# A change to a kernel

A Trainium2 kernel in Tile for eight cores. Each change is traced through the code before it is run; then its result is given, and at the end why.

## The inputs

From the reference program:

~~~python
D_MODEL = 1024
BATCH = 1
SEQ = 256
DEPTH = 1
HEAD_DIM = 64
N_HEADS_SB = 8
N_HEADS_MOBA = 8
D_SB = N_HEADS_SB * HEAD_DIM
D_MOBA = N_HEADS_MOBA * HEAD_DIM
SB_Q_BLOCK = 128
MOBA_BLOCK = 256
MOBA_TOPK = 3
MOBA_Q_CHUNK = 16
REL_BUCKETS = 32
REL_MAX_DIST = 128
N_EXPERTS = 32
TOP_K = 4
D_EXPERT = D_MODEL
SWIGLU_LIMIT = 7.0
SWIGLU_ALPHA = 1.702
RMS_EPS = 1e-6
IN_SPLIT_POINTS = (D_SB, 2 * D_SB, 3 * D_SB, 3 * D_SB + D_MOBA, 3 * D_SB + 2 * D_MOBA, 3 * D_SB + 3 * D_MOBA, 3 * D_SB + 3 * D_MOBA + D_MODEL)
D_IN_PROJ = 3 * D_SB + 3 * D_MOBA + 2 * D_MODEL
kernel_name = "hybrid_stickbreak_moba_moe_block"
_gather_blocks = jax.vmap(jax.vmap(lambda blk, idx: blk[idx]))
_drawn_inputs = setup_float32
def setup_float32(seed: int = 0) -> dict:
    key = jax.random.key(0)
    ks = jax.random.split(key, 15)
    f32 = jnp.float32
    nrm = lambda k, shape, s: jax.random.normal(k, shape, f32) * s
    return {
        "x": nrm(ks[0], (BATCH, SEQ, D_MODEL), 1.0),
        "norm_mix_g": 1.0 + nrm(ks[1], (DEPTH, D_MODEL), 0.02),
        "w_in": nrm(ks[2], (DEPTH, D_MODEL, D_IN_PROJ), D_MODEL ** -0.5),
        "w_proj_sb": nrm(ks[3], (DEPTH, D_SB, D_MODEL), D_SB ** -0.5),
        "w_proj_moba": nrm(ks[4], (DEPTH, D_MOBA, D_MODEL), D_MOBA ** -0.5),
        "w_out": nrm(ks[5], (DEPTH, D_MODEL, D_MODEL), D_MODEL ** -0.5),
        "rel_bias": nrm(ks[6], (REL_BUCKETS, N_HEADS_MOBA), 0.5),
        "norm_ffn_g": 1.0 + nrm(ks[7], (DEPTH, D_MODEL), 0.02),
        "w_router": nrm(ks[8], (DEPTH, D_MODEL, N_EXPERTS), D_MODEL ** -0.5),
        "b_router": nrm(ks[9], (DEPTH, N_EXPERTS), 0.01),
        "w_gate_up": nrm(ks[10], (DEPTH, N_EXPERTS, D_MODEL, 2 * D_EXPERT), D_MODEL ** -0.5),
        "b_gate_up": nrm(ks[11], (DEPTH, N_EXPERTS, 2 * D_EXPERT), 0.02),
        "w_down": nrm(ks[12], (DEPTH, N_EXPERTS, D_EXPERT, D_MODEL), D_EXPERT ** -0.5),
        "b_down": nrm(ks[13], (DEPTH, N_EXPERTS, D_MODEL), 0.02),
        "norm_final_g": 1.0 + nrm(ks[14], (D_MODEL,), 0.02),
    }
def setup_float32(seed=0):
    import zlib
    import numpy as np
    out = dict(_drawn_inputs(seed))
    spreads = {}
    factors = {'b_gate_up': 5.383, 'b_down': 6.134, 'norm_final_g': 2.876}
    for name, (base, spread) in spreads.items():
        noise = np.random.default_rng([zlib.crc32(name.encode()), seed]).standard_normal(out[name].shape)
        drawn = base * np.exp(spread * noise) if base else spread * noise
        out[name] = __import__('jax').numpy.asarray(drawn.astype(out[name].dtype))
    for name, factor in factors.items():
        out[name] = (out[name] * factor).astype(out[name].dtype)
    return out
def setup_inputs():
    return {k: jnp.asarray(v).astype(jnp.bfloat16) for k, v in setup_float32(0).items()}
~~~

## The kernel

This version passes the check below. Parts that the changes do not touch are left out, as marked.

~~~python
import math
import numpy as np
import ml_dtypes
import concourse.bass as bass
from concourse import mybir
from concourse.kernels.custom_comms.mesh import tile_mesh_einops_device
BF = mybir.dt.bfloat16
F32 = mybir.dt.float32
I32 = mybir.dt.int32
A = mybir.AluOpType
AF = mybir.ActivationFunctionType
AX = mybir.AxisListType
G8 = [list(range(8))]
C8 = ("core_a", "core_b", "hbm")
NEG = -1.0e30
NW = 32
CAP = 64
DEPTH = 3
HPT = BF
def input_shard_spec():
    return {
        "w_gate_up": (None, C8, None, None),
        "b_gate_up": (None, C8, None),
        "w_down": (None, C8, None, None),
        "b_down": (None, C8, None),
        "w_proj_sb": (None, None, C8),
        "w_proj_moba": (None, None, C8),
        "w_out": (None, C8, None),
        "rel_bias": (None, C8),
    }
def _buckets():
    n = np.arange(256)
    nf = np.maximum(n, 1).astype(np.float32)
    large = 16 + (np.log(nf / np.float32(16)) / np.float32(math.log(8)) * np.float32(16)).astype(np.int32)
    large = np.minimum(large, 31)
    return np.where(n < 16, n, large)
def _consts():
    i = np.arange(128)
    ident = np.eye(128, dtype=np.float32)
    iota = np.broadcast_to(np.arange(1, CAP + 1, dtype=np.float32)[None, :], (128, CAP))
    m = np.arange(32)
    rsum = np.concatenate([((i[:, None] % 16) * 2 + a == m[None, :]) for a in range(2)], axis=1).astype(np.float32)
    cb = np.concatenate([ident, iota, rsum], axis=1).astype(ml_dtypes.bfloat16)
    oh = np.zeros((33, 384), np.float32)
    b = _buckets()
    for j in range(256):
        oh[b[255 - j], j] = 1.0
    oh[32, 256:] = NEG
    return cb, oh.astype(ml_dtypes.bfloat16)
def overflow(tc, ps, sb, ins, big, hall, gov, bgu, sel, ident, ovt, acc0):
    nc = tc.nc
    hT = sb.tile([128, 8, 256], BF, name="o_hT", tag="B4")
    acc = [sb.tile([128, 1024], F32, name="o_acc", tag=t) for t in ("C4", "F4")]
    ge = sb.tile([128, 2], F32, name="o_ge")
    w = big[:, 2048:4096].rearrange("p (k g c) -> p k g c", k=8, g=2)
    wd = big[:, 4096:5120]
    for a in range(2):
        nc.vector.memset(acc[a][:], 0.0)
    for k in range(8):
        t = ps.tile([128, 256], BF, name="o_t", tag="hpu", bufs=2)
        for a in range(2):
            nc.tensor.transpose(t[:, a * 128:(a + 1) * 128], hall[:, a, k * 128:(k + 1) * 128], ident)
        nc.vector.tensor_copy(hT[:, k, :], t[:])
    gu = ins["w_gate_up"][0].rearrange("e (k p) c -> p e k c", p=128)
    dn = ins["w_down"][0]
    def add(y):
        for a in range(2):
            for u in range(2):
                o = acc[a][:, u * 512:(u + 1) * 512]
                nc.vector.scalar_tensor_tensor(out=o, in0=y[2 * a + u][:], scalar=ge[:, a:a + 1], in1=o, op0=A.mult, op1=A.add)
    def ytiles():
        return [ps.tile([128, 512], F32, name="o_y", tag=t, bufs=n) for t, n in (("y20", 1), ("y21", 1), ("hpu", 2), ("hpu", 2))]
    with tc.For_i(0, 4) as e:
        rows = sb.tile([128, 128], BF, name="o_r", tag="tb")
        nc.vector.tensor_copy(ge[:], gov[:, :, bass.ds(e, 1)].rearrange("p a e -> p (a e)"))
        nc.vector.tensor_copy(rows[:], sel[:, bass.ds(e, 1), :].rearrange("p e c -> p (e c)"))
        with tc.For_i(0, 8) as f:
            for g in range(2):
                nc.scalar.dma_start(out=w[:, :, g, :], in_=gu[:, bass.ds(e, 1), :, bass.ds(f * 128 + g * 1024, 128)].rearrange("p e k c -> p (e k) c"))
            nc.scalar.dma_start(out=wd, in_=dn[bass.ds(e, 1), bass.ds(f * 128, 128), :].rearrange("e p c -> (e p) c"))
            bg = sb.tile([128, 2, 128], BF, name="o_bg", tag="toep")
            for g in range(2):
                nc.vector.tensor_copy(bg[:, g, :], bgu[:, bass.ds(f * 128 + g * 1024, 128)])
            p = ps.tile([128, 2, 256], F32, name="o_p", tag="hpg", bufs=2)
            for g in range(2):
                nc.tensor.matmul(p[:, g, :], lhsT=bg[:, g, :], rhs=rows[:].unsqueeze(1).broadcast_to([128, 2, 128]), start=g == 0, stop=False, skip_group_check=True)
                for k in range(8):
                    nc.tensor.matmul(p[:, g, :], lhsT=w[:, k, g, :], rhs=hT[:, k, :], start=False, stop=k == 7, skip_group_check=True)
            g5 = sb.tile([128, 256], F32, name="o_g", tag="E2")
            uu = sb.tile([128, 256], F32, name="o_u", tag="uu")
            th = sb.tile([128, 256], F32, name="o_h", tag="th")
            ac = sb.tile([128, 256], BF, name="o_a", tag="qT")
            nc.vector.tensor_scalar(out=g5[:], in0=p[:, 0, :], scalar1=7.0, scalar2=0.5, op0=A.min, op1=A.mult)
            nc.scalar.activation(th[:], g5[:], AF.Tanh, scale=1.702)
            nc.vector.tensor_scalar(out=uu[:], in0=p[:, 1, :], scalar1=7.0, scalar2=-7.0, op0=A.min, op1=A.max)
            nc.vector.scalar_tensor_tensor(out=uu[:], in0=uu[:], scalar=1.0, in1=g5[:], op0=A.add, op1=A.mult)
            nc.vector.scalar_tensor_tensor(out=ac[:], in0=th[:], scalar=1.0, in1=uu[:], op0=A.add, op1=A.mult)
            y = ytiles()
            for a in range(2):
                for u in range(2):
                    nc.tensor.matmul(y[2 * a + u][:], lhsT=ac[:, a * 128:(a + 1) * 128], rhs=wd[:, u * 512:(u + 1) * 512], start=True, stop=True)
            add(y)
    for a in range(2):
        nc.vector.tensor_copy(ovt[:, a, :], acc[a][:])
        nc.tensor.matmul(acc0[a][:], lhsT=ident, rhs=ovt[:, a, 0:512], start=False, stop=False, skip_group_check=True)
def kernel(tc, ins, outs):
    nc = tc.nc
    out = outs[0]
    cb_np, oh_np = _consts()
    cb_d = nc.inline_tensor(cb_np, name="cb_const")
    oh_d = nc.inline_tensor(oh_np, name="oh_const")
    pid = nc.partition_id()
    w_in = ins["w_in"]
    x = ins["x"]
    with tc.sbuf_pool(name="wpool", bufs=NW) as wpool, tc.sbuf_pool(name="main", bufs=1) as sb:
        xs = sb.tile([128, 2, 1024], BF, name="xs", tag="A4")
        wi = sb.tile([128, 8, 640], BF, name="wi", tag="D10")
        cb = sb.tile([128, 256], BF, name="cb")
        grm = sb.tile([8, 128], BF, name="grm")
        grf = sb.tile([8, 128], BF, name="grf")
        gm = sb.tile([128, 8], F32, name="gm")
        gf = sb.tile([128, 8], F32, name="gf")
        rb = sb.tile([33, 1], BF, name="rb")
        oh = sb.tile([33, 384], BF, name="oh")
        wv = w_in[0].rearrange("(k p) c -> p k c", p=128)
        def wi_load(eng, src, dst, n=64):
            eng.dma_start(out=wi[:, :, dst:dst + n], in_=wv[:, :, bass.ds(pid * n + src, n)])
        nc.vector.memset(rb[:], 1.0)
        nc.sync.dma_start(out=xs[:, 0, :], in_=x[0, 0:128, :])
        nc.scalar.dma_start(out=cb[:], in_=cb_d[:, :])
        nc.gpsimd.dma_start(out=grm[:], in_=ins["norm_mix_g"][0].rearrange("(k p) -> k p", p=128))
        nc.sync.dma_start(out=xs[:, 1, :], in_=x[0, 128:256, :])
        nc.gpsimd.dma_start(out=rb[0:32, :], in_=ins["rel_bias"][:, :])
        nc.gpsimd.dma_start(out=oh[:], in_=oh_d[:, :])
        wp = sb.tile([128, 2, 4, 128], BF, name="wp", tag="wp2")
        nc.scalar.dma_start(out=wp[:, 0], in_=ins["w_proj_sb"][0].rearrange("(p j) c -> p j c", j=4))
        wi_load(nc.sync, 0, 0)
        wi_load(nc.sync, 1536, 64)
        wi_load(nc.sync, 512, 128)
        wi_load(nc.sync, 2048, 192)
        wi_load(nc.sync, 1024, 256)
        wi_load(nc.sync, 2560, 320)
        wi_load(nc.sync, 3072, 384, 128)
        wi_load(nc.sync, 4096, 512, 128)
        ident = cb[:, 0:128]
        iota = cb[:, 128:192]
        rsum = cb[:, 192:256].rearrange("p (a m) -> p a m", a=2)
        der = sb.tile([128, 6, 128], BF, name="der")
        nones, ones, zmask, tris, ntri, flip = (der[:, n, :] for n in range(6))
        identf = sb.tile([128, 128], F32, name="identf")
        bo = sb.tile([128, 4, 32], F32, name="bo")
        bo1 = sb.tile([128, 32], F32, name="bo1")
        nc.vector.memset(nones, -1.0)
        nc.vector.memset(ones, 1.0)
        def derived():
            nc.gpsimd.affine_select(out=ntri, in_=nones, pattern=[[-1, 128]], base=0, channel_multiplier=1, compare_op=A.is_ge, fill=0.0)
            nc.gpsimd.affine_select(out=flip, in_=ones, pattern=[[1, 128]], base=-127, channel_multiplier=1, compare_op=A.is_equal, fill=0.0)
            nc.gpsimd.tensor_scalar(out=zmask, in0=ntri, scalar1=-NEG, scalar2=None, op0=A.mult)
            nc.gpsimd.tensor_scalar(out=tris, in0=ntri, scalar1=1.0, scalar2=None, op0=A.add)
            nc.gpsimd.tensor_copy(identf[:], ident)
            nc.vector.tensor_reduce(out=bo1[:], in_=ident.rearrange("p (v t) -> p t v", v=4), axis=AX.X, op=A.add)
            nc.vector.tensor_scalar(out=bo[:], in0=bo1[:].unsqueeze(1).broadcast_to([128, 4, 32]), scalar1=1.0 / 1024, scalar2=None, op0=A.mult)
        wo = sb.tile([128, 1024], BF, name="wo", tag="wo2")
        wr = sb.tile([128, 8, 32], BF, name="wr")
        xo = sb.tile([128, 256], BF, name="xo")
        gqs = {}
        gfb = sb.tile([128, 256], BF, name="gfb")
        gn32 = sb.tile([32, 1024], BF, name="gn32")
        brb = sb.tile([32, 32], BF, name="brb")
        bgu = sb.tile([128, 2048], BF, name="bgu")
        bdn = sb.tile([128, 1024], BF, name="bdn")
        def late_loads():
            nc.sync.dma_start(out=wp[:, 1], in_=ins["w_proj_moba"][0].rearrange("(p j) c -> p j c", j=4))
            nc.sync.dma_start(out=wo[:], in_=ins["w_out"][0])
        def late_pool_loads():
            nc.gpsimd.memset(bgu[:], 0.0)
            nc.gpsimd.memset(bdn[:], 0.0)
            nc.gpsimd.dma_start(out=grf[:], in_=ins["norm_ffn_g"][0].rearrange("(k p) -> k p", p=128))
            nc.gpsimd.dma_start(out=wr[:], in_=ins["w_router"][0].rearrange("(k p) e -> p k e", p=128))
            nc.gpsimd.dma_start(out=xo[:], in_=x[0, bass.ds(pid * 32, 32)].rearrange("t (v f) -> v t f", v=4))
            gq = gqs[0] = sb.tile([4, 512], BF, name="gq", tag="dg")
            nc.gpsimd.dma_start(out=gq[:, 0:256], in_=ins["norm_ffn_g"][0].rearrange("(v f) -> v f", v=4))
            nc.gpsimd.dma_start(out=gq[:, 256:512], in_=ins["norm_final_g"][:].rearrange("(v f) -> v f", v=4))
            nc.gpsimd.dma_start(out=brb[:], in_=ins["b_router"][0:1, :].broadcast_to([32, 32]))
            nc.gpsimd.dma_start(out=bgu[0:4, :], in_=ins["b_gate_up"][0])
            nc.gpsimd.dma_start(out=bdn[0:4, :], in_=ins["b_down"][0])
        wch = {}
        stream = []
        def wload(key, src, shape):
            t = wpool.tile(shape, BF, name="wt", tag="w")
            n = 2 if len(wch) < 20 else 1
            w = shape[-1] // n
            for i in range(n):
                d = nc.sync.dma_start(out=t[..., i * w:(i + 1) * w], in_=src[..., i * w:(i + 1) * w])
                back = DEPTH + (len(wch) < 23) + 2 * (shape[-1] == 256)
                if len(stream) >= back:
                    tc.add_manual_dep(d.ins, stream[-back].ins.name, mybir.DependencyInfo(mybir.DependencyClass.Sync, mybir.DependencyReason.DATA))
                stream.append(d)
            wch[key] = t
        def load_gu(e):
            gu = ins["w_gate_up"][0, e].rearrange("(k p) c -> p k c", p=128)
            for k in range(8):
                wload(("g", e, k), gu[:, k, :], [128, 2048])
        def load_dn(e):
            dn = ins["w_down"][0, e].rearrange("(k p) c -> p k c", p=128)
            for u in range(2):
                for f4 in range(2):
                    wload(("d", e, u, f4), dn[:, 4 * f4:4 * f4 + 4, u * 512:(u + 1) * 512], [128, 4, 512])
        def load_dn23():
            dn = ins["w_down"][0].rearrange("e (k p) c -> e p k c", p=128)
            for v in range(4):
                for i, (f0, f1) in enumerate(((0, 6), (6, 8)) if v == 3 else ((0, 8),)):
                    for e in (2, 3):
                        wload(("d", e, v, i), dn[e, :, f0:f1, v * 256:(v + 1) * 256], [128, f1 - f0, 256])
# ... lines 215 to 217 left out
        tiny = sb.tile([1, 8], F32, name="tiny")
        nc.vector.memset(tiny[:], 0.0)
        nc.scalar.activation(tiny[:, 0:1], tiny[:, 1:2], AF.Softplus)
        onesf = sb.tile([128, 128], F32, name="onesf")
        nc.vector.memset(onesf[:], 1.0)
        ep = sb.tile([128, 1], F32, name="ep")
        nc.vector.memset(ep[:], 256e-6)
        epp = sb.tile([1, 1], F32, name="epp")
        nc.vector.memset(epp[:], 1.0)
        mh = sb.tile([128, 2], F32, name="mh")
        nc.vector.memset(mh[:], -0.5)
        ovt = sb.tile([128, 2, 1024], BF, name="ovt")
        vz = sb.tile([128, 2, 2, 2, 128], BF, name="vz")
        nc.gpsimd.memset(vz[:], 0.0)
        gTb = sb.tile([128, 256], BF, name="gTb")
        nc.gpsimd.memset(ovt[:], 0.0)
        nc.gpsimd.memset(gTb[:], 0.0)
        yall = sb.tile([128, 2, 4, 256], BF, name="yall", tag="B4")
        hx = sb.tile([128, 2048], BF, name="hx", tag="F4")
        hall = sb.tile([128, 2, 1024], BF, name="hall", tag="A4")
        gall = sb.tile([128, 2, 32], F32, name="gall")
        with tc.psum_pool(name="psA", bufs=8) as ps, tc.collective(replica_groups=G8, shared_outs=[yall[:], hx[:], hall[:], gall[:]], sems=4) as cc:
            def pst(n, dt=F32, p=128):
                return ps.tile([p, n], dt, name="pt", tag="ps")
            xnT = sb.tile([128, 8, 256], BF, name="xnT", tag="C4")
            sq = sb.tile([128, 1024], BF, name="sq", tag="sq")
            ss = sb.tile([128, 2], F32, name="ss")
            rx = sb.tile([128, 2], F32, name="rx")
            for a in range(2):
                nc.scalar.activation(sq[:], xs[:, a, :], AF.Square, scale=1.0 / 32, accum_out=ss[:, a:a + 1])
            g_t = pst(8, BF)
            nc.tensor.transpose(g_t[:], grm[:], ident[0:8, 0:8])
            nc.vector.tensor_copy(gm[:], g_t[:])
            for a in range(2):
                for k4 in range(2):
                    tp = pst(512, BF)
                    for k in range(4):
                        nc.tensor.transpose(tp[:, k * 128:(k + 1) * 128], xs[:, a, (k4 * 4 + k) * 128:(k4 * 4 + k + 1) * 128], ident)
                    nc.vector.tensor_tensor(out=xnT[:, k4 * 4:k4 * 4 + 4, a * 128:(a + 1) * 128], in0=tp[:].rearrange("p (k t) -> p k t", k=4), in1=gm[:, k4 * 4:k4 * 4 + 4].unsqueeze(2).broadcast_to([128, 4, 128]), op=A.mult)
            nc.gpsimd.tensor_scalar(out=ss[:], in0=ss[:], scalar1=1e-6, scalar2=None, op0=A.add)
            powx = nc.gpsimd.tensor_tensor(out=rx[:], in0=ss[:], in1=mh[:], op=A.pow)
            dg = sb.tile([128, 256], F32, name="dg", tag="dg")
            for a in range(2):
                nc.vector.tensor_scalar(out=dg[:, a * 128:(a + 1) * 128], in0=ident, scalar1=rx[:, a:a + 1], scalar2=None, op0=A.mult)
            tb_ps = pst(512)
            nc.tensor.matmul(tb_ps[0:1, 0:384], lhsT=rb[:], rhs=oh[:], start=True, stop=True)
            tb = sb.tile([1, 384], BF, name="tb")
            nc.vector.tensor_copy(tb[:], tb_ps[0:1, 0:384])
            toep = sb.tile([128, 256], BF, name="toep")
            row = tb[0:1, 0:1]
            tsrc = bass.AP(tensor=row.tensor, offset=row.offset, ap=[list(row.ap[0]), [1, 128], [1, 256]])
            tload = nc.gpsimd.dma_start(out=toep[:], in_=tsrc)
            derived()
            with tc.issue_after(tload.ins):
                late_pool_loads()
            q_ps, k_ps = pst(256), pst(256)
            v_ps = pst(256)
            for k in range(8):
                nc.tensor.matmul(q_ps[:], lhsT=wi[:, k, 0:128], rhs=xnT[:, k, :], start=k == 0, stop=k == 7)
            rb_ps = pst(256)
            nc.tensor.matmul(rb_ps[:], lhsT=onesf[:], rhs=dg[:], start=True, stop=True)
            rB = sb.tile([128, 256], F32, name="rB")
# ... lines 280 to 282 left out
            qT = sb.tile([128, 256], BF, name="qT")
            kT = sb.tile([128, 256], BF, name="kT")
# ... lines 285 to 300 left out
            def vd(n, a, m):
                return vz[:, n, a, m, :].rearrange("p (q m j) -> p m q j", m=2, j=4)[:, m]
# ... lines 303 to 307 left out
            sp = sb.tile([128, 384], BF, name="sp")
            spf = sb.tile([128, 384], F32, name="spf", tag="spf")
            spl = sb.tile([128, 384], BF, name="spl")
# ... lines 311 to 321 left out
            mx = sb.tile([128, 2], F32, name="mx")
            sm = sb.tile([128, 2], F32, name="sm")
            pr = sb.tile([128, 384], BF, name="pr")
# ... lines 325 to 328 left out
            at = sb.tile([128, 384], BF, name="at")
            nc.scalar.activation(at[:], z_ps[:, 0:384], AF.Exp)
            atl = sb.tile([128, 384], BF, name="atl")
            nc.scalar.activation(spf[:], z_ps[:, 0:384], AF.Exp)
            nc.vector.tensor_tensor(out=atl[:], in0=spf[:], in1=at[:], op=A.subtract)
            nc.vector.reciprocal(sm[:], sm[:])
            for a, (lo, hi) in enumerate(rng):
                nc.vector.tensor_scalar(out=pr[:, lo:hi], in0=pr[:, lo:hi], scalar1=sm[:, a:a + 1], scalar2=None, op0=A.mult)
            pT_ps = pst(384, BF)
            for i in range(3):
                nc.tensor.transpose(pT_ps[:, i * 128:(i + 1) * 128], pr[:, i * 128:(i + 1) * 128], ident)
            pT = sb.tile([128, 384], BF, name="pT")
            nc.vector.tensor_copy(pT[:], pT_ps[:])
            y_ps = pst(256)
            for n, (v_, a_) in enumerate(((0, at), (1, at), (0, atl))):
                nc.tensor.matmul(y_ps[:], lhsT=vz[:, v_, 0, 0, :], rhs=a_[:, 0:256], start=n == 0, stop=False, skip_group_check=True)
# ... lines 345 to 348 left out
            yT = sb.tile([128, 256], BF, name="yT", tag="yT")
            nc.vector.tensor_copy(yT[:], y_ps[:])
            inc = cc.remote_dma_broadcast_einops(yall[:].rearrange("p m j f -> p (m j) f"), yT[:], remote_sem=cc.sems[0], repeat="R (q x) f -> S (R q) x f", sizes={"q": 16, "x": 8})
            cc.wait_inc(cc.sems[0], inc, acquire=[yall[:]])
            g_ps = pst(512)
            for m in range(2):
                for k in range(8):
                    nc.tensor.matmul(g_ps[:, m * 256:(m + 1) * 256], lhsT=wi[:, k, 384 + m * 128:512 + m * 128], rhs=xnT[:, k, :], start=k == 0, stop=k == 7)
            ge = sb.tile([128, 512], F32, name="ge", tag="E2")
            nc.vector.tensor_tensor(out=ge[:].rearrange("p (m t) -> p m t", m=2), in0=g_ps[:].rearrange("p (m t) -> p m t", m=2), in1=rB[:].unsqueeze(1).broadcast_to([128, 2, 256]), op=A.mult)
            nc.scalar.activation(ge[:], ge[:], AF.Tanh, scale=0.5)
            m_ps = pst(256)
            m2_ps = pst(256)
            for m, o_ in enumerate((m_ps, m2_ps)):
                for j in range(4):
                    nc.tensor.matmul(o_[:], lhsT=wp[:, m, j, :], rhs=yall[:, m, j, :], start=j == 0, stop=j == 3)
            mg = sb.tile([128, 256], F32, name="mg", tag="spf")
            mg2 = sb.tile([128, 256], F32, name="mg2")
            mT = sb.tile([128, 256], BF, name="mT")
            nc.vector.scalar_tensor_tensor(out=mg[:], in0=ge[:, 0:256], scalar=1.0, in1=m_ps[:], op0=A.add, op1=A.mult)
            nc.vector.scalar_tensor_tensor(out=mg2[:], in0=ge[:, 256:512], scalar=1.0, in1=m2_ps[:], op0=A.add, op1=A.mult)
            mL = sb.tile([128, 256], BF, name="mL")
            nc.vector.tensor_tensor(out=mg[:], in0=mg[:], in1=mg2[:], op=A.add)
            nc.scalar.copy(mT[:], mg[:])
            nc.vector.tensor_tensor(out=mL[:], in0=mg[:], in1=mT[:], op=A.subtract)
            hp = sb.tile([128, 4, 2, 256], HPT, name="hp", tag="C4")
            for hh in range(2):
                for a in range(2):
                    o_ps = pst(512)
                    nc.tensor.matmul(o_ps[:], lhsT=mT[:, a:a + 255:2], rhs=wo[:, hh * 512:(hh + 1) * 512], start=True, stop=False)
                    nc.tensor.matmul(o_ps[:], lhsT=mL[:, a:a + 255:2], rhs=wo[:, hh * 512:(hh + 1) * 512], start=False, stop=True)
                    if a == 0:
                        nc.vector.tensor_copy(hp[:, 2 * hh:2 * hh + 2, a, :], o_ps[:].rearrange("p (v f) -> p v f", v=2))
                    else:
                        nc.scalar.copy(hp[:, 2 * hh:2 * hh + 2, a, :], o_ps[:].rearrange("p (v f) -> p v f", v=2))
            inc = cc.remote_dma_broadcast_einops(hx[:], hp[:].rearrange("p v a f -> p (v a f)"), remote_sem=cc.sems[1], rearrange="R (S p) f -> S (R p) f", sizes={"p": 16})
            selv = sb.tile([4, 128], BF, name="selv", tag="tb")
            nc.vector.tensor_copy(selv[:].rearrange("p (v t) -> p v t", v=4), ident[0:4, 0:4].unsqueeze(2).broadcast_to([4, 4, 32]))
            gb_ps = pst(256)
            nc.tensor.matmul(gb_ps[:], lhsT=selv[:], rhs=gqs[0][:, 0:256], start=True, stop=True)
            nc.scalar.copy(gfb[:], gb_ps[:])
            for u in range(2):
                gn_ps = pst(512)
                for i in range(2):
                    v = 2 * u + i
                    nc.tensor.matmul(gn_ps[0:32, i * 256:(i + 1) * 256], lhsT=selv[:, v * 32:(v + 1) * 32], rhs=gqs[0][:, 256:512], start=i == 0, stop=i == 1, skip_group_check=True)
                nc.scalar.copy(gn32[:, u * 512:(u + 1) * 512], gn_ps[0:32, :])
            cc.wait_inc(cc.sems[1], inc, acquire=[hx[:]])
            hr_ps = pst(256)
            for v in range(4):
                for a in range(2):
                    nc.tensor.matmul(hr_ps[v * 32:(v + 1) * 32, :], lhsT=rsum[:, a, :], rhs=hx[:, v * 512 + a * 256:v * 512 + a * 256 + 256], start=a == 0, stop=a == 1, tile_position=(0, v * 32), skip_group_check=True)
            gf_t = pst(8, BF)
            nc.tensor.transpose(gf_t[:], grf[:], ident[0:8, 0:8])
            nc.vector.tensor_copy(gf[:], gf_t[:])
            wrf = sb.tile([128, 8, 32], F32, name="wrf", tag="dg")
            nc.gpsimd.tensor_tensor(out=wrf[:], in0=wr[:], in1=gf[:].unsqueeze(2).broadcast_to([128, 8, 32]), op=A.mult)
            h = sb.tile([128, 256], F32, name="h")
            nc.vector.scalar_tensor_tensor(out=h[:], in0=hr_ps[:], scalar=0.5, in1=xo[:], op0=A.mult, op1=A.add)
            ssh = sb.tile([128, 1], F32, name="ssh")
            nc.scalar.activation(sq[:, 0:256], h[:], AF.Square, accum_out=ssh[:])
            hT_ps = pst(256)
            for b in range(2):
                nc.tensor.transpose(hT_ps[:, b * 128:(b + 1) * 128], h[:, b * 128:(b + 1) * 128], identf[:])
            rh_ps = pst(1)
            nc.tensor.matmul(rh_ps[:], lhsT=bo[:].rearrange("p v t -> p (v t)"), rhs=ssh[:], start=True, stop=True)
            rh = sb.tile([128, 1], F32, name="rh")
            nc.vector.tensor_scalar(out=rh[:], in0=rh_ps[:], scalar1=1e-6, scalar2=None, op0=A.add)
            nc.gpsimd.tensor_tensor(out=rh[:], in0=rh[:], in1=mh[:, 0:1], op=A.pow)
            hn = sb.tile([128, 256], BF, name="hn")
            hT = sb.tile([128, 256], F32, name="hT", tag="spf")
            nc.vector.tensor_copy(hT[:], hT_ps[:])
            nc.vector.scalar_tensor_tensor(out=hn[:], in0=h[:], scalar=rh[:, 0:1], in1=gfb[:], op0=A.mult, op1=A.mult)
            inch = 0
            for v in range(4):
                inch += cc.remote_dma_broadcast_einops(hall[:, :, v * 256:(v + 1) * 256], hn[v * 32:(v + 1) * 32, :], remote_sem=cc.sems[2], repeat="R (p a) f -> S (R p) a f", sizes={"a": 2, "p": 16})
            l_ps = pst(32)
            for k in range(8):
                lo = k % 2 * 128 + k // 2 * 32
                nc.tensor.matmul(l_ps[0:32, :], lhsT=hT[:, lo:lo + 32], rhs=wrf[:, k, :], start=k == 0, stop=k == 7)
            lg = sb.tile([32, 32], F32, name="lg")
            nc.vector.scalar_tensor_tensor(out=lg[:], in0=l_ps[0:32, :], scalar=rh[0:32, 0:1], in1=brb[:], op0=A.mult, op1=A.add)
            m8 = sb.tile([32, 8], F32, name="m8")
            nc.vector.max(m8[:], lg[:])
            nm = sb.tile([32, 1], F32, name="nm")
            nc.vector.tensor_scalar(out=nm[:], in0=m8[:, 0:1], scalar1=-1.0, scalar2=None, op0=A.mult)
            el = sb.tile([32, 32], F32, name="el")
            nc.scalar.activation(el[:], lg[:], AF.Exp, bias=nm[:])
            sg = sb.tile([32, 1], F32, name="sg")
            eg = sb.tile([32, 32], F32, name="eg")
            nc.vector.scalar_tensor_tensor(out=eg[:], in0=lg[:], scalar=m8[:, 3:4], in1=el[:], op0=A.is_ge, op1=A.mult, accum_out=sg[:])
            nc.vector.reciprocal(sg[:], sg[:])
            gt = sb.tile([32, 32], F32, name="gt")
            nc.vector.tensor_scalar(out=gt[:], in0=eg[:], scalar1=sg[:], scalar2=None, op0=A.mult)
            inc = cc.remote_dma_broadcast_einops(gall[:], gt[:], remote_sem=cc.sems[3], repeat="R (p a) f -> S (R p) a f", sizes={"a": 2, "p": 16})
            cc.wait_inc(cc.sems[3], inc, acquire=[gall[:]])
            cc.wait_inc(cc.sems[2], inch, acquire=[hall[:]])
            gl = sb.tile([128, 2, 4], F32, name="gl")
            nc.vector.tensor_copy(gl[:], gall[:, :, bass.ds(pid * 4, 4)])
            mkb = sb.tile([128, 2, 4], BF, name="mkb")
            nc.vector.tensor_scalar(out=mkb[:], in0=gl[:], scalar1=0.0, scalar2=None, op0=A.is_gt)
            glb = sb.tile([128, 2, 4], BF, name="glb")
            nc.vector.tensor_copy(glb[:], gl[:])
            pos_ps = pst(8)
            nc.tensor.matmul(pos_ps[:, 0:8], lhsT=tris, rhs=mkb[:].rearrange("p a e -> p (a e)"), start=True, stop=False, skip_group_check=True)
            nc.tensor.matmul(pos_ps[:, 4:8], lhsT=ones, rhs=mkb[:, 0, :], start=False, stop=True, skip_group_check=True)
            pm = sb.tile([128, 8], F32, name="pm")
            nc.vector.scalar_tensor_tensor(out=pm[:], in0=pos_ps[:], scalar=1.0, in1=mkb[:].rearrange("p a e -> p (a e)"), op0=A.add, op1=A.mult)
            cnt_ps = pst(4)
            for a in range(2):
                nc.tensor.matmul(cnt_ps[:], lhsT=ones, rhs=mkb[:, a, :], start=a == 0, stop=a == 1)
            cmax = sb.tile([1, 1], F32, name="cmax")
            nc.vector.tensor_reduce(out=cmax[:], in_=cnt_ps[0:1, :], axis=AX.X, op=A.max)
            cint = sb.tile([1, 1], I32, name="cint")
            nc.vector.tensor_copy(cint[:], cmax[:])
            gov = sb.tile([128, 2, 4], F32, name="gov")
            nc.vector.scalar_tensor_tensor(out=gov[:].rearrange("p a e -> p (a e)"), in0=pm[:], scalar=float(CAP), in1=gl[:].rearrange("p a e -> p (a e)"), op0=A.is_gt, op1=A.mult)
            P = sb.tile([128, 2, 4, CAP], BF, name="P")
            nc.vector.tensor_tensor(out=P[:].rearrange("p a e c -> p (a e) c"), in0=iota.unsqueeze(1).broadcast_to([128, 8, CAP]), in1=pm[:].unsqueeze(2).broadcast_to([128, 8, CAP]), op=A.is_equal)
            big = sb.tile([128, 5120], BF, name="big", tag="D10")
            hg = big[:, 0:2048].rearrange("p (k c) -> p k c", k=8)
            for k2 in range(4):
                gp = pst(512)
                for kk in range(2):
                    k = k2 * 2 + kk
# ... lines 474 to 479 left out
            sel = sb.tile([128, 4, 128], BF, name="sel")
            nc.vector.tensor_copy(sel[:], ident[:, 0:4].unsqueeze(2).broadcast_to([128, 4, 128]))
            PT = sb.tile([128, 2, 256], BF, name="PT", tag="wo2")
# ... lines 483 to 490 left out
            gsl = sb.tile([128, 2], F32, name="gsl")
# ... lines 492 to 497 left out
        with tc.psum_pool(name="psB", bufs=1) as ps:
# ... lines 499 to 501 left out
            def gate_up(e):
                hp2 = [ps.tile([128, 8, CAP], F32, name="hps", tag=t, bufs=2) for t in ("hpg", "hpu")]
# ... lines 504 to 509 left out
                g5 = sb.tile([128, 8, CAP], F32, name="g5", tag="E2")
                uu = sb.tile([128, 8, CAP], F32, name="uu", tag="uu")
                th = sb.tile([128, 8, CAP], F32, name="th", tag="th")
                ac = sb.tile([128, 8, CAP], BF, name="ac", tag="wp2") if e == 2 else sb.tile([128, 8, CAP], BF, name="ac", tag="ac", bufs=2)
# ... lines 514 to 520 left out
            def down(j, y2, w, es=(0, 1)):
                for f in range(8):
                    for i in es:
                        nc.tensor.matmul(y2[64 * i:64 * i + 64, :], lhsT=acs[2 * j + i][:, f, :], rhs=w(2 * j + i, f), start=f == 0, stop=f == 7, skip_group_check=True)
            ssf = sb.tile([32, 4], F32, name="ssf")
            ssp = sb.tile([32, 1], F32, name="ssp")
            hhl = sb.tile([128, 2, 256], BF, name="hhl", tag="dg")
            nc.gpsimd.tensor_copy(hhl[:, 0, :], h[:])
            nc.gpsimd.tensor_tensor(out=hhl[:, 1, :], in0=h[:], in1=hhl[:, 0, :], op=A.subtract)
            zero = sb.tile([128, 32], BF, name="zero", tag="yT")
            nc.gpsimd.memset(zero[:], 0.0)
            yc2 = sb.tile([128, 128], BF, name="yc2", tag="tb")
            accs = {}
            incs = {}
            def acc_of(u, ov):
                tags = ("hpg", "hpu") if u else ("acc0", "acc1")
                accs[u] = [ps.tile([128, 512], F32, name="acc", tag=t, bufs=2 if u else 1) for t in tags]
                for a in range(2):
                    nc.tensor.matmul(accs[u][a][:], lhsT=gTb[:, a * 128:(a + 1) * 128], rhs=bdn[:, u * 512:(u + 1) * 512], start=True, stop=False, skip_group_check=True)
                    if ov:
                        nc.tensor.matmul(accs[u][a][:], lhsT=ident, rhs=ovt[:, a, u * 512:(u + 1) * 512], start=False, stop=False, skip_group_check=True)
            def combine(c0, c1, j):
                u = c0 // 512
                for a in range(2):
                    nc.tensor.matmul(accs[u][a][:, c0 - u * 512:c1 - u * 512], lhsT=PT[:, j, a * 128:(a + 1) * 128], rhs=yb[j][:, c0:c1], start=False, stop=j == 1, skip_group_check=True)
            def send(v):
                res = big[:, 2048 + v * 512:2560 + v * 512]
                nc.vector.tensor_copy(res[:, 0:256], accs[v // 2][0][:, v % 2 * 256:v % 2 * 256 + 256])
                nc.scalar.copy(res[:, 256:512], accs[v // 2][1][:, v % 2 * 256:v % 2 * 256 + 256])
                incs[v] = cc.remote_dma_broadcast_einops(rx2[:, v, :], res, remote_sem=cc.sems[v], rearrange="R (S p) f -> S (R p) f", sizes={"p": 16})
            def receive(v):
                cc.wait_inc(cc.sems[v], incs[v], acquire=[rx2[:, v, :]])
                for a in range(2):
                    nc.tensor.matmul(rrs[v], lhsT=rsum[:, a, :], rhs=rx2[:, v, a * 256:(a + 1) * 256], start=False, stop=a == 1, skip_group_check=True)
# ... lines 555 to 557 left out
            E = mybir.EngineType
# ... lines 559 to 561 left out
            rx2 = sb.tile([128, 4, 512], BF, name="rx2", tag="B4")
            fall = sb.tile([128, 4, 2, 256], BF, name="fall", tag="F4")
            yba = sb.tile([128, 2, 1024], BF, name="yba", tag="C4")
            yb = [yba[:, 0, :], yba[:, 1, :]]
            with tc.collective(replica_groups=G8, shared_outs=[rx2[:], fall[:]], sems=8) as cc:
                with tc.manual_schedule(engines={mybir.EngineType.PE}):
# ... lines 568 to 571 left out
                    for u in range(2):
                        y2 = ps.tile([128, 512], F32, name="y2", tag=f"y2{u}")
# ... lines 574 to 583 left out
                    def rr_of(vs, tag, bufs):
                        t = ps.tile([32, 512], F32, name="rr", tag=tag, bufs=bufs)
                        for i, v in enumerate(vs):
                            rrs[v] = t[:, i * 256:(i + 1) * 256]
                            for n in range(2):
                                nc.tensor.matmul(rrs[v], lhsT=ident[:, v * 32:(v + 1) * 32], rhs=hhl[:, n, :], start=i + n == 0, stop=False, skip_group_check=True)
                    rr_of((0, 1), "hpg", 2)
                    nc.scalar.activation(tiny[:, 4:5], th3[0][0:1, 0, 0:1], AF.Sqrt, bias=epp[0:1, :], scale=0.0)
                    def wsl(v, c0=0, c1=256):
                        def w(e, f):
                            i = int(v == 3 and f >= 6)
                            return wch[("d", e, v, i)][:, f - 6 * i, c0:c1]
                        return w
                    def warm(n):
                        for _ in range(n):
                            nc.tensor.matmul(rrs[0], lhsT=zero[:], rhs=gTb[:], start=False, stop=False, skip_group_check=True)
                    warm(10)
                    for v in range(3):
                        y2 = ps.tile([128, 256], F32, name="y2", tag=f"y2{v % 2}")
# ... lines 603 to 614 left out
                    ya = ps.tile([128, 128], F32, name="y2a", tag="y21")
                    yc = ps.tile([128, 128], F32, name="y2b", tag="hpu", bufs=2)
# ... lines 617 to 634 left out
                rrg = sb.tile([32, 4, 256], F32, name="rrg", tag="A4")
                fo = sb.tile([32, 4, 256], BF, name="fo", tag="th")
                def square(v):
                    nc.scalar.activation(sq[0:32, 0:256], rrs[v], AF.Square, accum_out=ssf[:, v:v + 1])
                def gain(v):
                    nc.vector.tensor_tensor(out=rrg[:, v, :], in0=rrs[v], in1=gn32[:, v * 256:(v + 1) * 256], op=A.mult)
# ... lines 641 to 649 left out
                rf = sb.tile([32, 1], F32, name="rf")
# ... lines 651 to 665 left out
~~~

## The check

Each version is built for the chip and then run in the instruction-level simulator with its race detector on. The run must end, and the outputs must be finite and agree with the reference within bounds. A version can fail by a data race, a semaphore race, a deadlock, NaN or inf, wrong values, a read of memory that it has not written, or a refusal by the build. The simulator fills memory that was never written with NaN and refuses most reads of bytes that still belong to an earlier tile. Tile gives a tile its slot at its first write; tiles of one tag take their slots in the order in which the code first writes them, while other ready work may be reordered; a deadlock over slots is found when the kernel is built.

## Change 1, to the kernel above

~~~diff
--- before.py
+++ after.py
@@ -35,18 +35,12 @@
     large = np.minimum(large, 31)
     return np.where(n < 16, n, large)
 def _consts():
-    i = np.arange(128)
-    ident = np.eye(128, dtype=np.float32)
-    iota = np.broadcast_to(np.arange(1, CAP + 1, dtype=np.float32)[None, :], (128, CAP))
-    m = np.arange(32)
-    rsum = np.concatenate([((i[:, None] % 16) * 2 + a == m[None, :]) for a in range(2)], axis=1).astype(np.float32)
-    cb = np.concatenate([ident, iota, rsum], axis=1).astype(ml_dtypes.bfloat16)
     oh = np.zeros((33, 384), np.float32)
     b = _buckets()
     for j in range(256):
         oh[b[255 - j], j] = 1.0
     oh[32, 256:] = NEG
-    return cb, oh.astype(ml_dtypes.bfloat16)
+    return oh.astype(ml_dtypes.bfloat16)
 def overflow(tc, ps, sb, ins, big, hall, gov, bgu, sel, ident, ovt, acc0):
     nc = tc.nc
     hT = sb.tile([128, 8, 256], BF, name="o_hT", tag="B4")
@@ -106,30 +100,37 @@
 def kernel(tc, ins, outs):
     nc = tc.nc
     out = outs[0]
-    cb_np, oh_np = _consts()
-    cb_d = nc.inline_tensor(cb_np, name="cb_const")
-    oh_d = nc.inline_tensor(oh_np, name="oh_const")
+    oh_d = nc.inline_tensor(_consts(), name="oh_const")
     pid = nc.partition_id()
     w_in = ins["w_in"]
     x = ins["x"]
     with tc.sbuf_pool(name="wpool", bufs=NW) as wpool, tc.sbuf_pool(name="main", bufs=1) as sb:
         xs = sb.tile([128, 2, 1024], BF, name="xs", tag="A4")
         wi = sb.tile([128, 8, 640], BF, name="wi", tag="D10")
-        cb = sb.tile([128, 256], BF, name="cb")
+        zid = sb.tile([128, 384], BF, name="zid")
+        iotat = sb.tile([128, CAP], BF, name="iotat")
+        rsumt = sb.tile([128, 64], BF, name="rsumt")
+        xsel = sb.tile([128, 2, 32], BF, name="xsel")
+        iotai = sb.tile([128, CAP], I32, name="iotai", tag="mg2")
         grm = sb.tile([8, 128], BF, name="grm")
-        grf = sb.tile([8, 128], BF, name="grf")
         gm = sb.tile([128, 8], F32, name="gm")
-        gf = sb.tile([128, 8], F32, name="gf")
+        gf = sb.tile([128, 8], BF, name="gf")
         rb = sb.tile([33, 1], BF, name="rb")
         oh = sb.tile([33, 384], BF, name="oh")
         wv = w_in[0].rearrange("(k p) c -> p k c", p=128)
         def wi_load(eng, src, dst, n=64):
             eng.dma_start(out=wi[:, :, dst:dst + n], in_=wv[:, :, bass.ds(pid * n + src, n)])
+        der = sb.tile([128, 6, 128], BF, name="der")
+        nones, ones, zmask, tris, ntri, flip = (der[:, n, :] for n in range(6))
+        ident = zid[:, 128:256]
+        iota = iotat[:]
+        rsum = rsumt[:].rearrange("p (a m) -> p a m", a=2)
+        nc.vector.memset(ones, 1.0)
+        nc.gpsimd.affine_select(out=ident, in_=ones, pattern=[[-1, 128]], base=0, channel_multiplier=1, compare_op=A.is_equal, fill=0.0)
         nc.vector.memset(rb[:], 1.0)
         nc.sync.dma_start(out=xs[:, 0, :], in_=x[0, 0:128, :])
-        nc.scalar.dma_start(out=cb[:], in_=cb_d[:, :])
         nc.gpsimd.dma_start(out=grm[:], in_=ins["norm_mix_g"][0].rearrange("(k p) -> k p", p=128))
-        nc.sync.dma_start(out=xs[:, 1, :], in_=x[0, 128:256, :])
+        nc.scalar.dma_start(out=xs[:, 1, :], in_=x[0, 128:256, :])
         nc.gpsimd.dma_start(out=rb[0:32, :], in_=ins["rel_bias"][:, :])
         nc.gpsimd.dma_start(out=oh[:], in_=oh_d[:, :])
         wp = sb.tile([128, 2, 4, 128], BF, name="wp", tag="wp2")
@@ -142,27 +143,29 @@
         wi_load(nc.sync, 2560, 320)
         wi_load(nc.sync, 3072, 384, 128)
         wi_load(nc.sync, 4096, 512, 128)
-        ident = cb[:, 0:128]
-        iota = cb[:, 128:192]
-        rsum = cb[:, 192:256].rearrange("p (a m) -> p a m", a=2)
-        der = sb.tile([128, 6, 128], BF, name="der")
-        nones, ones, zmask, tris, ntri, flip = (der[:, n, :] for n in range(6))
-        identf = sb.tile([128, 128], F32, name="identf")
         bo = sb.tile([128, 4, 32], F32, name="bo")
         bo1 = sb.tile([128, 32], F32, name="bo1")
         nc.vector.memset(nones, -1.0)
-        nc.vector.memset(ones, 1.0)
+        nc.vector.memset(zid[:, 0:128], 0.0)
+        nc.vector.memset(zid[:, 256:384], 0.0)
+        nc.vector.memset(rsumt[:], 0.0)
         def derived():
             nc.gpsimd.affine_select(out=ntri, in_=nones, pattern=[[-1, 128]], base=0, channel_multiplier=1, compare_op=A.is_ge, fill=0.0)
             nc.gpsimd.affine_select(out=flip, in_=ones, pattern=[[1, 128]], base=-127, channel_multiplier=1, compare_op=A.is_equal, fill=0.0)
             nc.gpsimd.tensor_scalar(out=zmask, in0=ntri, scalar1=-NEG, scalar2=None, op0=A.mult)
             nc.gpsimd.tensor_scalar(out=tris, in0=ntri, scalar1=1.0, scalar2=None, op0=A.add)
-            nc.gpsimd.tensor_copy(identf[:], ident)
+            nc.gpsimd.iota(iotai[:], pattern=[[1, CAP]], base=1, channel_multiplier=0)
+            nc.gpsimd.tensor_copy(iotat[:], iotai[:])
+            for a in range(2):
+                nc.gpsimd.tensor_scalar(out=xsel[:, a, :], in0=zid[:, bass.ds(pid * 32 + 128 * (1 - a), 32)], scalar1=2.0, scalar2=None, op0=A.mult)
+            t16 = sb.tile([128, 16], F32, name="t16")
+            nc.vector.tensor_reduce(out=t16[:], in_=ident.rearrange("p (g q) -> p q g", q=16), axis=AX.X, op=A.add)
+            for a in range(2):
+                nc.vector.tensor_copy(rsum[:, a, :].rearrange("p (q b) -> p b q", b=2)[:, a], t16[:])
             nc.vector.tensor_reduce(out=bo1[:], in_=ident.rearrange("p (v t) -> p t v", v=4), axis=AX.X, op=A.add)
             nc.vector.tensor_scalar(out=bo[:], in0=bo1[:].unsqueeze(1).broadcast_to([128, 4, 32]), scalar1=1.0 / 1024, scalar2=None, op0=A.mult)
         wo = sb.tile([128, 1024], BF, name="wo", tag="wo2")
         wr = sb.tile([128, 8, 32], BF, name="wr")
-        xo = sb.tile([128, 256], BF, name="xo")
         gqs = {}
         gfb = sb.tile([128, 256], BF, name="gfb")
         gn32 = sb.tile([32, 1024], BF, name="gn32")
@@ -175,9 +178,8 @@
         def late_pool_loads():
             nc.gpsimd.memset(bgu[:], 0.0)
             nc.gpsimd.memset(bdn[:], 0.0)
-            nc.gpsimd.dma_start(out=grf[:], in_=ins["norm_ffn_g"][0].rearrange("(k p) -> k p", p=128))
-            nc.gpsimd.dma_start(out=wr[:], in_=ins["w_router"][0].rearrange("(k p) e -> p k e", p=128))
-            nc.gpsimd.dma_start(out=xo[:], in_=x[0, bass.ds(pid * 32, 32)].rearrange("t (v f) -> v t f", v=4))
+            nc.gpsimd.dma_start(out=gf[:], in_=ins["norm_ffn_g"][0].rearrange("(p k) -> p k", k=8))
+            nc.gpsimd.dma_start(out=wr[:], in_=ins["w_router"][0].rearrange("(p k) e -> p k e", k=8))
             gq = gqs[0] = sb.tile([4, 512], BF, name="gq", tag="dg")
             nc.gpsimd.dma_start(out=gq[:, 0:256], in_=ins["norm_ffn_g"][0].rearrange("(v f) -> v f", v=4))
             nc.gpsimd.dma_start(out=gq[:, 256:512], in_=ins["norm_final_g"][:].rearrange("(v f) -> v f", v=4))
@@ -371,6 +373,10 @@
             nc.vector.tensor_tensor(out=mg[:], in0=mg[:], in1=mg2[:], op=A.add)
             nc.scalar.copy(mT[:], mg[:])
             nc.vector.tensor_tensor(out=mL[:], in0=mg[:], in1=mT[:], op=A.subtract)
+            hr_ps = pst(256)
+            for v in range(4):
+                for a in range(2):
+                    nc.tensor.matmul(hr_ps[v * 32:(v + 1) * 32, :], lhsT=xsel[:, a, :], rhs=xs[:, a, v * 256:(v + 1) * 256], start=a == 0, stop=False, tile_position=(0, v * 32), skip_group_check=True)
             hp = sb.tile([128, 4, 2, 256], HPT, name="hp", tag="C4")
             for hh in range(2):
                 for a in range(2):
@@ -382,7 +388,7 @@
                     else:
                         nc.scalar.copy(hp[:, 2 * hh:2 * hh + 2, a, :], o_ps[:].rearrange("p (v f) -> p v f", v=2))
             inc = cc.remote_dma_broadcast_einops(hx[:], hp[:].rearrange("p v a f -> p (v a f)"), remote_sem=cc.sems[1], rearrange="R (S p) f -> S (R p) f", sizes={"p": 16})
-            selv = sb.tile([4, 128], BF, name="selv", tag="tb")
+            selv = sb.tile([4, 128], BF, name="selv")
             nc.vector.tensor_copy(selv[:].rearrange("p (v t) -> p v t", v=4), ident[0:4, 0:4].unsqueeze(2).broadcast_to([4, 4, 32]))
             gb_ps = pst(256)
             nc.tensor.matmul(gb_ps[:], lhsT=selv[:], rhs=gqs[0][:, 0:256], start=True, stop=True)
@@ -394,22 +400,15 @@
                     nc.tensor.matmul(gn_ps[0:32, i * 256:(i + 1) * 256], lhsT=selv[:, v * 32:(v + 1) * 32], rhs=gqs[0][:, 256:512], start=i == 0, stop=i == 1, skip_group_check=True)
                 nc.scalar.copy(gn32[:, u * 512:(u + 1) * 512], gn_ps[0:32, :])
             cc.wait_inc(cc.sems[1], inc, acquire=[hx[:]])
-            hr_ps = pst(256)
             for v in range(4):
                 for a in range(2):
-                    nc.tensor.matmul(hr_ps[v * 32:(v + 1) * 32, :], lhsT=rsum[:, a, :], rhs=hx[:, v * 512 + a * 256:v * 512 + a * 256 + 256], start=a == 0, stop=a == 1, tile_position=(0, v * 32), skip_group_check=True)
-            gf_t = pst(8, BF)
-            nc.tensor.transpose(gf_t[:], grf[:], ident[0:8, 0:8])
-            nc.vector.tensor_copy(gf[:], gf_t[:])
+                    nc.tensor.matmul(hr_ps[v * 32:(v + 1) * 32, :], lhsT=rsum[:, a, :], rhs=hx[:, v * 512 + a * 256:v * 512 + a * 256 + 256], start=False, stop=a == 1, tile_position=(0, v * 32), skip_group_check=True)
             wrf = sb.tile([128, 8, 32], F32, name="wrf", tag="dg")
             nc.gpsimd.tensor_tensor(out=wrf[:], in0=wr[:], in1=gf[:].unsqueeze(2).broadcast_to([128, 8, 32]), op=A.mult)
             h = sb.tile([128, 256], F32, name="h")
-            nc.vector.scalar_tensor_tensor(out=h[:], in0=hr_ps[:], scalar=0.5, in1=xo[:], op0=A.mult, op1=A.add)
+            nc.vector.tensor_scalar(out=h[:], in0=hr_ps[:], scalar1=0.5, scalar2=None, op0=A.mult)
             ssh = sb.tile([128, 1], F32, name="ssh")
             nc.scalar.activation(sq[:, 0:256], h[:], AF.Square, accum_out=ssh[:])
-            hT_ps = pst(256)
-            for b in range(2):
-                nc.tensor.transpose(hT_ps[:, b * 128:(b + 1) * 128], h[:, b * 128:(b + 1) * 128], identf[:])
             rh_ps = pst(1)
             nc.tensor.matmul(rh_ps[:], lhsT=bo[:].rearrange("p v t -> p (v t)"), rhs=ssh[:], start=True, stop=True)
             rh = sb.tile([128, 1], F32, name="rh")
@@ -417,15 +416,14 @@
             nc.gpsimd.tensor_tensor(out=rh[:], in0=rh[:], in1=mh[:, 0:1], op=A.pow)
             hn = sb.tile([128, 256], BF, name="hn")
             hT = sb.tile([128, 256], F32, name="hT", tag="spf")
-            nc.vector.tensor_copy(hT[:], hT_ps[:])
+            nc.vector.transpose(out=hT[:].rearrange("p (k t) -> p k t", k=8), in_=h[:].rearrange("p (j k) -> p k j", k=8))
             nc.vector.scalar_tensor_tensor(out=hn[:], in0=h[:], scalar=rh[:, 0:1], in1=gfb[:], op0=A.mult, op1=A.mult)
             inch = 0
             for v in range(4):
                 inch += cc.remote_dma_broadcast_einops(hall[:, :, v * 256:(v + 1) * 256], hn[v * 32:(v + 1) * 32, :], remote_sem=cc.sems[2], repeat="R (p a) f -> S (R p) a f", sizes={"a": 2, "p": 16})
             l_ps = pst(32)
             for k in range(8):
-                lo = k % 2 * 128 + k // 2 * 32
-                nc.tensor.matmul(l_ps[0:32, :], lhsT=hT[:, lo:lo + 32], rhs=wrf[:, k, :], start=k == 0, stop=k == 7)
+                nc.tensor.matmul(l_ps[0:32, :], lhsT=hT[:, k * 32:k * 32 + 32], rhs=wrf[:, k, :], start=k == 0, stop=k == 7)
             lg = sb.tile([32, 32], F32, name="lg")
             nc.vector.scalar_tensor_tensor(out=lg[:], in0=l_ps[0:32, :], scalar=rh[0:32, 0:1], in1=brb[:], op0=A.mult, op1=A.add)
             m8 = sb.tile([32, 8], F32, name="m8")
~~~

### Trace

1. Hunks in order.
 - `_consts` returns only `oh`; the host-built identity, iota and rsum go.
 - `cb` (512 B a partition) goes. New are `zid` [128,384], `iotat`, `rsumt`, `xsel`, and `iotai` (I32, tag `mg2`). `gf` becomes BF and `grf` goes. `der` moves up, `ident` is `zid[:, 128:256]`, built by `affine_select`. `xs[:, 1]` loads on the scalar queue.
 - `identf` and `xo` go. `derived` gains the iota, `xsel`, `t16` and `rsum` writes.
 - `gf` and `wr` load as `(p k)`.
 - `hr_ps` is opened earlier, with eight matmuls from `xs`; the later eight use `start=False`. `selv` leaves tag `tb`.
 - `h` becomes a plain scaling, the PE transposes become `nc.vector.transpose`, and the logits index `k * 32`.

2. Is the built identity right? `pattern=[[-1, 128]]`, base 0, multiplier 1 gives p - j. Where that is 0 the one is kept, elsewhere 0.0 fills. Row 0 keeps column 0, row 64 column 64, row 127 column 127. `nc.vector.memset(ones, 1.0)` comes before it in the code and Tile places the wait across engines. Readers use the same name `ident`: the transposes, `selv`, `sel`, `PT`. GpSimd reads and writes SBUF only here, which the engine may do.

3. Does `iota` equal the old table? Base 1, step 1 over 64 gives 1, 2, ..., 64, with multiplier 0 for all partitions, then `tensor_copy` casts to bf16, exact below 256. `iotai` takes 256 B in the slot of `mg2`, which is 1024 B. It is first written in `derived()`, and `mg2` is first written well after the yall exchange. Its only reader is the copy into `iotat`, so the slot is free by then.

4. Does `rsum` match? `t16[p, q]` sums `ident[p, 16g + q]` over g, which is 1 when p % 16 == q. For a = 0 it goes to columns 0, 2, ..., 30; for a = 1 to 1, 3, ..., 31. Row 17, a = 1: q = 1, column 3, and the old formula gives (17 % 16) * 2 + 1 = 3. The other columns come from `nc.vector.memset(rsumt[:], 0.0)`. Equal, for both uses of `rsum`.

5. Does `xsel` pick the core's tokens, and stay in bounds? The start is `pid * 32 + 128 * (1 - a)`. Core 0: a = 0 starts at 128, identity columns 0 to 31; a = 1 starts at 0, zeros. Core 3: a = 0 starts at 224, columns 96 to 127. Core 4: a = 0 starts at 256, zeros; a = 1 starts at 128, columns 0 to 31, token 128 + t. Core 7: a = 0 covers 352 to 384, the tile's exact end, and a = 1 starts at 224. Both zero flanks are written by `memset(zid[:, 0:128], 0.0)` and `memset(zid[:, 256:384], 0.0)`.

6. Does the residual come out at the right scale? The matmul puts 2·x[pid*32 + t, v*256 + f] at row v*32 + t, the layout that `xo` had through `t (v f) -> v t f`. Halving the total gives x + 0.5·sum, the old expression. The factor 2.0 is exact in bf16 and the sum stays fp32 in PSUM.

7. Do the accumulate flags hold across the gap? For v = 0, a = 0 starts on quadrant 0, then a = 1 adds; v = 3 does so on quadrant 3. The Trainium skill's PSUM page says that a starting matmul clears the bits of its bank on the quadrants it writes. Each v owns one quadrant, so no start clears another's bits. The later eight all have `start=False` and add onto set bits. The tile owns a bank, since PSUM tiles are padded to one, so the starts in `o_ps`, `gb_ps` and `gn_ps` fall elsewhere.

8. Can holding `hr_ps` starve the eight `ps` slots? After it come four `o_ps`, one `gb_ps`, two `gn_ps`: seven tiles. The eighth is `rh_ps`, which needs `ssh`, which needs `h`, the sole reader of `hr_ps`. Even with a strict rotation the slot is free when `rh_ps` writes.

9. Do the router indices agree? `h` has row v*32 + t and column f = j*8 + k. The input view `p (j k) -> p k j` gives block k of 32 values j. The vector transpose works on 32×32 blocks by the skill's VectorE page, so partition v*32 + j, column k*32 + t gets h[v*32 + t, j*8 + k]. That feature is v*256 + j*8 + k = (v*32 + j)*8 + k, which is p*8 + k with p = v*32 + j. `wr` and `gf` under `(p k)` hold just that. First k = 0 reads columns 0 to 31, k = 4 reads 128 to 159, k = 7 reads 224 to 255; all partitions carry data. Both operands of the transpose are fp32 and in SBUF; the skill gives no fp32 restriction for it.

10. New names and tags: `gf` is written by the Pool DMA before `wrf` reads it. bf16 gains equal the former fp32 copy of bf16 data. `selv` in its own slot loses no wait, since nothing shares that slot. `wrf` still follows `gq` in tag `dg`, whose readers precede it. Space: removed 512 + 256 + 512 + 512 B plus 16 from `gf`; added 768 + 128 + 128 + 128 + 64 + 256 = 1472 B, so it shrinks.

11. `xs` now lives longer, and `hall` shares tag `A4`. Can peers' rows reach the slot while the new matmuls read `xs`? They would overwrite unless the collective's readiness for `hall` follows the release of `xs`, which depends on all its accessors. The earlier code has the same dependence on the Square and transpose reads inside the collective; here the release moves behind `m_ps` and `m2_ps`, which wait for `yall`.

12. Could that close a cycle? If readiness were one signal for all of `shared_outs`, sent before `yT` may go out, then: `hall` needs `xs` released, that needs the `hr_ps` matmuls, these follow the `m_ps` matmuls in the tag order, those need `yall` from peers, which need readiness. If readiness is per buffer, `hall` becomes ready after the `hr_ps` matmuls, and its send comes only after `hn`; no cycle. The printed lines do not show the granularity, and the Trainium skill does not say. The risk stays open but is not proved.

13. Left-out lines could still name `identf`, `xo`, `cb` or `grf`; none of the printed ones does.

14. Weighing: the arithmetic, indices, flags and space close by number. The one place of doubt is the longer life of `xs` in `A4` beside the shared `hall`, which could appear as a build-time deadlock. The riskiest new access is the `rhs=xs[:, a, ...]` read; ordering by slot release closes it against data loss. The forecast is a pass, with deadlock as the main alternative.

Verdict before the run: it passes the check (chance of passing: 66 in 100).

### Result

The version deadlocked.

~~~text
concourse.bass_interp.DeadlockException: Deadlock detected!
Tile hall_256 (needed by I-262, InstRemoteDMABroadcastHostgenTriggerAnt from kernel.py::241) is waiting for a slot of tag 'A4' of pool 'main' (bufs=1); all of that tag's slots are held by xs_107.
Tile wrf_533 (needed by I-534, InstTensorTensor from kernel.py::407) is waiting for a slot of tag 'dg' of pool 'main' (bufs=1); all of that tag's slots are held by gq_326.
Tile zero_657 (needed by I-658, InstMemset from kernel.py::529) is waiting for a slot of tag 'yT' of pool 'main' (bufs=1); all of that tag's slots are held by yT_441.
Tile wt_1114 (needed by I-1115, InstDMACopy from kernel.py::196) is waiting for a slot of tag 'w' of pool 'wpool' (bufs=32); all of that tag's slots are held by wt_153, wt_156, wt_159, wt_162, wt_165, wt_168, wt_171, wt_174, wt_177, wt_180, wt_183, wt_186, wt_189, wt_192, wt_195, wt_198, wt_201, wt_204, wt_207, wt_210, wt_213, wt_215, wt_217, wt_219, wt_221, wt_223, wt_225, wt_227, wt_229, wt_231, wt_233, wt_235.
If the tiles on a line above must be live at the same time, raise bufs= for their tag or give some of them another tag.
Core 0, ins I-443, InstRemoteDMABroadcastHostgenTriggerAnt from kernel.py::353 deadlocked waiting for instruction I-262, InstRemoteDMABroadcastHostgenTriggerAnt from kernel.py::241 to complete in instruction I-443
Core 0, ins I-444, InstRemoteWaitInc from kernel.py::354 deadlocked waiting for instruction I-262, InstRemoteDMABroadcastHostgenTriggerAnt from kernel.py::241 to complete in instruction I-444
Core 0, ins I-444, InstRemoteWaitInc from kernel.py::354 deadlocked waiting for instruction I-443, InstRemoteDMABroadcastHostgenTriggerAnt from kernel.py::353 to complete in instruction I-444
Core 0, ins I-467, InstMatmult from kernel.py::366 deadlocked waiting for instruction I-444, InstRemoteWaitInc from kernel.py::354 to complete in instruction I-467
[cut]
~~~

## Trying a fix

Step 12 drew this cycle and left it open: hall_256 (I-262, tag A4) waits for xs_107, whose late hr_ps readers follow I-444's yall wait, and I-443 waits for I-262. The xs reads must precede the yT send; moving hall to its own tag would cost 4096 B.

~~~diff
--- before.py
+++ after.py
@@ -349,4 +349,8 @@
                 nc.tensor.matmul(y_ps[:], lhsT=vz[:, v_, 0, 1, :], rhs=pT[:, 0:256], start=False, stop=v_ == 1, skip_group_check=True)
                 nc.tensor.matmul(y_ps[:, 128:256], lhsT=vz[:, v_, 1, 1, :], rhs=pT[:, 256:384], start=False, stop=v_ == 1, skip_group_check=True)
+            hr_ps = pst(256)
+            for v in range(4):
+                for a in range(2):
+                    nc.tensor.matmul(hr_ps[v * 32:(v + 1) * 32, :], lhsT=xsel[:, a, :], rhs=xs[:, a, v * 256:(v + 1) * 256], start=a == 0, stop=False, tile_position=(0, v * 32), skip_group_check=True)
             yT = sb.tile([128, 256], BF, name="yT", tag="yT")
             nc.vector.tensor_copy(yT[:], y_ps[:])
@@ -374,8 +378,4 @@
             nc.scalar.copy(mT[:], mg[:])
             nc.vector.tensor_tensor(out=mL[:], in0=mg[:], in1=mT[:], op=A.subtract)
-            hr_ps = pst(256)
-            for v in range(4):
-                for a in range(2):
-                    nc.tensor.matmul(hr_ps[v * 32:(v + 1) * 32, :], lhsT=xsel[:, a, :], rhs=xs[:, a, v * 256:(v + 1) * 256], start=a == 0, stop=False, tile_position=(0, v * 32), skip_group_check=True)
             hp = sb.tile([128, 4, 2, 256], HPT, name="hp", tag="C4")
             for hh in range(2):
~~~

The moved matmuls need only xs and xsel, so xs can be released and I-262 can run before any peer data is needed. SBUF is unchanged. hr_ps now also spans g_ps, m_ps and m2_ps, leaving seven of eight PSUM slots; each later tile drains without h until rh_ps. The remaining risks are a fault behind the deadlock, such as the fp32 strided vector transpose, and the live tiles of the left-out lines. A pass is likelier than not. Chance of passing: 77 in 100.

The patched version passed the check.

The run confirms that placing the eight `xsel` matmuls before `yT` breaks the cycle, and that the changed arithmetic and the fp32 vector transpose pass the check; the patched version was not run on a chip. It cures the fault. The wait I-444 only declares a count and holds no engine. What waits for it is I-467, the `m_ps` matmul that reads `yall`, and in change 1 the `hr_ps` matmuls came behind it, because tiles of tag `ps` are first written in the order of the code. The price is that `hr_ps` keeps its PSUM slot longer.

## Why change 1 failed

The message shows the deciding rule for `hall`: the collective's opening trigger, I-262, needs the slot of `hall`, and the first send, I-443, waits for I-262 although it writes only `yall`. With one trigger for the whole of `shared_outs`, every buffer in that list needs its slot before the first send. Before the change, the printed reads of `xs`, the Square and the transposes, needed nothing from a peer, so `xs` left tag `A4` without waiting for an exchange. The `dg`, `yT` and `w` lines of the message likely follow from the cycle.

On a chip. The build stops while the instructions are being ordered, so no program exists and nothing reaches a chip.

The trace in hindsight. Step 12 drew the right cycle, then left it open because "The printed lines do not show the granularity". The printed code gave reason to weigh it more: one `tc.collective(...)` call takes all four buffers in `shared_outs`. Step 14 ranked the deadlock below a pass all the same.

Step 11 rightly saw that the release of `xs` moves behind `m_ps` and `m2_ps`, which wait for `yall`. Step 14's remark on ordering by slot release answers overwriting, not the wait for a slot.

The patched version passed with the new identity, `rsum`, `xsel`, flags and router indices in place, so the steps that checked them, 2, 4 to 7 and 9, reached results that the check bears out.

To carry over. When a change adds a later read or write of a tile whose one-slot tag is shared with a collective's `shared_outs` buffer, check whether that access has to come after anything that needs the same collective's first send, by data or by the tag order. If it has to, and the tile takes the slot before that buffer, the collective's opening trigger waits for the slot and the order is a cycle.
